# Multi-block network forward pass with gated linear attention, Fourier mixing, feed-forward

A Trainium2 kernel in raw Bass, and a series of changes to it. Each change is traced through the code, then its result is given.

The kernel streams weight blocks through two slots: SP loads them, ACT and DVE split each into a high and a low part, and PE multiplies the parts in three products. The attention phase runs 16 heads as a pipeline in which PE projects head `i` while PE, ACT and DVE scan head `j`, sharing eight PSUM banks and single copies of `Q`, `K`, `V`, `KT` and `states`. Later phases do Fourier mixing, gated feed-forward layers in column groups of 8, 8 and 6, and a convolution and recurrence mix. Each engine runs its own instruction stream, and counting semaphores such as `pe_scan`, `act_scan`, `dve_scan` and `acc_free` order them, with waits written as iteration times signals per iteration plus a position. `phase_over` joins PE, ACT and DVE between phases.

## The inputs

The reference program's inputs, by name, type and shape:

~~~text
x: float32 [1, 512, 1024]
c: float32 [1, 1024]
ctx: float32 [1, 256, 1024]
c_ctx: float32 [1024]
ada_w: float32 [2, 1024, 3072]
ada_b: float32 [2, 3072]
norm_g: float32 [2, 1024]
hg_w_in: float32 [1, 1024, 10240]
hg_lb_logits: float32 [2, 2, 2048]
hg_norm_g: float32 [1, 128]
hg_w_out: float32 [1, 2048, 1024]
ft_w_in: float32 [1, 1024, 4096]
ft_w_out: float32 [1, 2048, 1024]
final_g: float32 [1024]
meta_tokens_2: float32 [16, 1024]
ffn1_norm_2: float32 [1, 1024]
ffn1_w_gu_2: float32 [1, 1024, 5632]
ffn1_w_down_2: float32 [1, 2816, 1024]
mix_norm_2: float32 [1, 1024]
w_in_2: float32 [1, 1024, 6144]
b_in_2: float32 [1, 6144]
rnn_conv_w_2: float32 [1, 4, 1024]
rnn_conv_b_2: float32 [1, 1024]
rg_w_a_2: float32 [1, 4, 256, 256]
rg_b_a_2: float32 [1, 1024]
rg_w_x_2: float32 [1, 4, 256, 256]
rg_b_x_2: float32 [1, 1024]
rg_lambda_2: float32 [1, 1024]
rnn_w_proj_2: float32 [1, 1024, 1024]
conv_dw_w_2: float32 [1, 31, 1024]
conv_dw_b_2: float32 [1, 1024]
conv_ln_g_2: float32 [1, 1024]
conv_ln_b_2: float32 [1, 1024]
conv_w_proj_2: float32 [1, 1024, 1024]
conv_b_proj_2: float32 [1, 1024]
w_out_2: float32 [1, 1024, 1024]
ffn2_norm_2: float32 [1, 1024]
ffn2_w_gu_2: float32 [1, 1024, 5632]
ffn2_w_down_2: float32 [1, 2816, 1024]
final_norm_2: float32 [1024]
~~~

## The kernel

This version passes the check below. Parts that the changes do not touch are left out, as marked.

~~~python
from contextlib import ExitStack
import numpy as np
import concourse.bass as bass
from concourse import mybir
F32 = mybir.dt.float32
F32R = mybir.dt.float32r
I32 = mybir.dt.int32
ALU = mybir.AluOpType
ACT = mybir.ActivationFunctionType
ds = bass.ds
P = 128
D = 1024
KD = D // P
E = 2048
HEADS = E // P
T = 512
TT = T // P
TC = 256
CT = TC // P
TA = TC + T
AT = TA // P
GROUPS = 8
META = 16
TM = META + T
HALF = TM // 2
DFF = 2816
FT = DFF // P
FF_GROUPS = (8, 8, 6)
DW = 31
RW = 4
EPS = 1e-6
LEVELS = 7
BLK = KD * P
BF = 258
# ... lines 35 to 39 left out
VEC = {}
# ... lines 41 to 44 left out
NVEC = _at
PER = {"head": 25, "mix": 80}
ORDER = ((0, 1, 2, 3, 4), (1, 0, 5, 4, 3))
class Own:
    def __init__(self, eng, sem):
        self.eng, self.sem, self.base, self.i, self.per, self.n = eng, sem, 0, 0, 0, 0
    def mark(self, instruction):
        instruction.then_inc(self.sem, 1)
        self.n += 1
    def wait(self):
        self.eng.wait_ge(self.sem, self.i * self.per + self.base + self.n)
    def link(self, instruction):
        self.mark(instruction)
        self.wait()
    def enter(self, i, per):
        self.base += self.n
        self.n, self.i, self.per = 0, i, per
    def leave(self, trips):
        assert self.n == self.per, f"{self.sem.name}: {self.n} signals an iteration, not {self.per}"
        self.base += trips * self.per
        self.n, self.i, self.per = 0, 0, 0
class Region:
    def __init__(self, nc, start):
        self.nc, self.at, self.start = nc, start, start
    def take(self, name, shape, dt=F32):
        size = int(np.prod(shape[1:])) * 4
        tensor = self.nc.alloc_sbuf_tensor_at(name, shape, dt, offset=self.at)
        self.at += (size + 31) // 32 * 32
        return tensor
    def over(self):
        return Region(self.nc, self.at)
def halves(ap):
    return ap.rearrange("p (a b) -> p a b", a=2)
def program(nc, wts, x_in, ctx_in, meta_in, vec_in, mask_in, ident_in, dft_in, chan_in, out):
    nblocks = wts.shape[0]
    with ExitStack() as top:
        def sem(name):
            return top.enter_context(nc.semaphore(name))
# ... lines 83 to 116 left out
        Q = h.take("Q", [P, 2, T])
        K = h.take("K", [P, 2, TA])
        ksum = h.take("ksum", [P, T])
        f_tree = h.take("f_tree", [P, 2, TA])
        V = h.take("V", [P, AT, P])
        KT = h.take("KT", [P, 4, P])
        ST = h.take("ST", [P, TT, P])
# ... lines 124 to 158 left out
        yst = mk.take("yst", [P, 2, T])
        rr, ii = mk.take("rr", [P, 2, TM]), mk.take("ii", [P, 2, TM])
        pp, dd = mk.take("pp", [P, 2, TM]), n2["tmp"][:, 0]
        m = m.over()
        mg_hi, mg_lo = m.take("mg_hi", [P, KD, T], F32R), m.take("mg_lo", [P, KD, T], F32R)
# ... lines 164 to 166 left out
        ps = top.enter_context(nc.psum_tensor("ps", [P, 8, T], F32))
        w_loaded = [sem(f"w_loaded{s}") for s in range(2)]
        hi_ready = [sem(f"hi_ready{s}") for s in range(2)]
        lo_ready = [sem(f"lo_ready{s}") for s in range(2)]
        w_used = [sem(f"w_used{s}") for s in range(2)]
        phase_over = sem("phase_over")
        vec_in_s, x_in_s, xc_in_s, const_in_s, dft_in_s, chan_in_s, x1_in_s, meta_in_s, out_s = [
            sem(n) for n in ("vec_loaded", "x_loaded", "ctx_loaded", "const_loaded", "dft_loaded",
                             "chan_loaded", "x1_loaded", "meta_loaded", "out_stored")]
        ident_in_s = sem("ident_loaded")
        consts_set = sem("consts_set")
        small = {e: sem(f"small_{e}") for e in ("act", "dve")}
        own_s = {e: sem(f"own_{e}") for e in ("act", "dve")}
        ada_done = sem("ada_done")
        acc_free = sem("acc_free")
        pe_scan, act_scan, dve_scan = sem("pe_scan"), sem("act_scan"), sem("dve_scan")
        PE_SCAN, ACT_SCAN, DVE_SCAN = 18, 8, 14
        def residual_sems(tag):
            return {k: sem(f"{tag}_{k}") for k in ("res", "sq", "add")}
        def norm_sems(tag):
            return {k: sem(f"{tag}_{k}") for k in ("sum", "mean", "root", "tmp", "hi", "lo")}
        N0, N0C, N1, NFIN, NF1, NMIX, NF2, NOUT = [
            norm_sems(t) for t in ("n0", "n0c", "n1", "nfin", "nf1", "nmix", "nf2", "nout")]
        R0, R0C, RC, RF, RA, RD1, RM, RD2 = [
            residual_sems(t) for t in ("r0", "r0c", "rc", "rf", "ra", "rd1", "rm", "rd2")]
        ada_c = sem("ada_c")
        ft_acc, pe_ft, act_ft, dve_ft = sem("ft_acc"), sem("pe_ft"), sem("act_ft"), sem("dve_ft")
        dft_split = {e: sem(f"dft_split_{e}") for e in ("act", "dve")}
        ffn = {t: {k: sem(f"{t}_{k}") for k in ("gate", "up", "hi", "lo")}
               for t in ("f1a", "f1b", "f1c", "f2a", "f2b", "f2c")}
        RP = {t: residual_sems(t) for t in ("f1a", "f1b", "f2a", "f2b")}
        mx_acc, mx_act, mx_dve = sem("mx_acc"), sem("mx_act"), sem("mx_dve")
        ln_pe, ln_act, ln_dve = sem("ln_pe"), sem("ln_act"), sem("ln_dve")
        mg_dve, mg_act = sem("mg_dve"), sem("mg_act")
        def col(name, j, n=1):
            return vec[:, ds(VEC[name] + j, n)]
        def row(t, j):
            return t[:, j] if isinstance(j, int) else t[:, ds(j, 1)].rearrange("p a n -> p (a n)")
        def rate(j):
            return rgc[:, 6:8].rearrange("p a k -> p (a k)")[:, ds(j, 1)]
        class Stream:
            def __init__(self):
                self.base, self.i, self.per = 0, 0, 0
            def enter(self, i, per):
                self.i, self.per = i, per
            def leave(self, trips):
                self.base += trips * self.per
                self.i = self.per = 0
            def slot(self, k):
                return k % 2, self.i * (self.per // 2) + (self.base // 2 + k // 2)
            def wait_done(self, eng, k):
                s, use = self.slot(k)
                eng.wait_ge(w_used[s], use + 2)
        block = top.enter_context(nc.Block())
        @block.sync
        def _(sp):
            with sp.Fori(0, nblocks // 2) as i:
                for s in range(2):
                    sp.wait_ge(lo_ready[s], i + 1)
                    sp.dma_start(w_raw[:, s], wts[ds(i * 2 + s, 1)].rearrange("a p n -> p (a n)")
                                 ).then_inc(w_loaded[s], 16)
        @block.gpsimd
        def _(pool):
# ... lines 230 to 239 left out
            pool.dma_start(hb[:, :, 0:META], meta_in).then_inc(meta_in_s, 16)
            pool.wait_ge(NOUT["lo"], KD)
            pool.dma_start(out, fin[:]).then_inc(out_s, 16)
            pool.wait_ge(out_s, 16)
        @block.tensor
        def _(pe):
            st = Stream()
            over = [0]
            def phase_end():
                over[0] += 1
                pe.drain().then_inc(phase_over, 1)
                pe.wait_ge(phase_over, 3 * over[0])
            def three(outs, whi, wlo, xhi, xlo, start, stop):
                for n, (w, x) in enumerate(((whi, xhi), (whi, xlo), (wlo, xhi))):
                    for o, xp in zip(outs, x):
                        last = nc.tensor.matmul(o, w, xp, start=start and n == 0,
                                                stop=stop and n == 2)
                return last
            def take(k):
                s, use = st.slot(k)
                pe.wait_ge(lo_ready[s], use + 2)
                return s
            def tiles(s, outs, xs, ks, start, stop, first=0):
                for n, k in enumerate(ks):
                    c = slice((first + n) * P, (first + n + 1) * P)
                    last = three(outs, w_hi[:, s, c], w_lo[:, s, c], *xs(k),
                                 start=start and n == 0, stop=stop and n == len(ks) - 1)
                return last
            def whole(hi, lo, a=0, b=T):
                return lambda k: ([hi[:, k, a:b]], [lo[:, k, a:b]])
            def halved(hi, lo):
                return lambda k: ([hi[:, k, 0:HALF], hi[:, k, HALF:TM]],
                                  [lo[:, k, 0:HALF], lo[:, k, HALF:TM]])
            def bank2(b):
                return [ps[:, b, 0:HALF], ps[:, b + 1, 0:HALF]]
# ... lines 275 to 286 left out
            with pe.Fori(0, KD) as i:
                st.enter(i, 2)
                for k in range(2):
                    s = take(k)
                    o = ps[:, 7, ds(i * 4 + 2 * k, 2)]
                    tiles(s, [o], whole(c_hi, c_lo, 0, 2), range(KD), True, True).then_inc(w_used[s], 1)
            st.leave(KD)
            mean(N0, T, st_sum[:, 0])
            pe.wait_ge(N0["root"], 1)
            mean(N0C, TC, st_sum[:, 1])
            pe.wait_ge(N0C["lo"], KD)
            pe.wait_ge(ident_in_s, 16)
            phase_end()
            def tile(t):
                return slice(t * P, (t + 1) * P)
            def halves_of(ap, n, half):
                return ap.rearrange("p (m h n) -> p m h n", h=2, n=n)[:, :, half]
            def pe_head(i, j):
                def free(k):
                    pe.wait_ge(acc_free, i * 6 + (k + 1))
                def project(k, part):
                    if i is None:
# ... lines 309 to 317 left out
                            last.then_inc(w_used[k % 2], 1)
                    elif part == "c":
                        tiles(k % 2, [ps[:, c, 0:TC]], whole(hc_hi, hc_lo, 0, TC), range(8), True, True
                              ).then_inc(w_used[k % 2], 1)
                    else:
                        s = take(k)
                        free(k)
                        tiles(s, [ps[:, c, 0:2]], whole(c_hi, c_lo, 0, 2), range(8), True, True
                              ).then_inc(w_used[s], 1)
                def dve(n):
                    pe.wait_ge(dve_scan, j * DVE_SCAN + n)
                def act(n):
                    pe.wait_ge(act_scan, j * ACT_SCAN + n)
                def turn_v(ts):
                    if j is None:
                        return
                    if len(ts) == TT:
                        pe.wait_ge(acc_free, j * 6 + 6)
                    else:
                        act(1)
                    for n, t in enumerate(ts):
                        last = nc.tensor.transpose(ps[:, 6, tile(n)], v_st[:, tile(t)], ident[:])
                    last.then_inc(pe_scan, 1)
                def diagonal():
                    if j is None:
# ... lines 343 to 348 left out
                def level(l):
# ... lines 350 to 353 left out
                        for d in range(2):
                            last = nc.tensor.matmul(
                                halves_of(ps[:, 5 - l % 2, tile(t)], 2 ** l, 1 - d),
                                K[:, d, tile(CT + t)], halves_of(Q[:, d, tile(t)], 2 ** l, 1 - d),
                                start=True, stop=True)
                    last.then_inc(pe_scan, 1)
                def steps(g_):
                    return [(n, d) for n in range(2 * g_, min(2 * g_ + 2, 5)) for d in range(2)]
                def turn_k(g_):
                    if j is None:
                        return
                    dve(8)
                    act(2 + g_)
                    for x, (n, d) in enumerate(steps(g_)):
                        last = nc.tensor.transpose(ps[:, 6, tile(x)], K[:, d, tile(ORDER[d][n])], ident[:])
                    last.then_inc(pe_scan, 1)
                def outer(g_):
                    if j is None:
                        return
                    act(3 + g_)
                    dve((8, 9, 10)[g_])
                    for x, (n, d) in enumerate(steps(g_)):
                        last = nc.tensor.matmul(ps[:, 4 + g_ % 2, tile(x)], KT[:, x], V[:, ORDER[d][n]],
                                                start=True, stop=True)
                    last.then_inc(pe_scan, 1)
                def output():
                    if j is None:
                        return
                    dve(12)
                    for t in range(TT):
                        o = ps[:, 7, tile(t)]
                        nc.tensor.matmul(o, V[:, CT + t], ST[:, t], start=True, stop=False)
                        nc.tensor.matmul(o, states[:, 1 + t, 0], Q[:, 0, tile(t)], start=False, stop=False)
                        last = nc.tensor.matmul(o, states[:, 4 - t, 1], Q[:, 1, tile(t)], start=False, stop=True)
                    last.then_inc(pe_scan, 1)
                def norm():
                    if j is None:
                        return
                    act(6)
                    nc.tensor.matmul(ps[:, 5], ones_h[:], osq[:], start=True, stop=True).then_inc(pe_scan, 1)
                project(0, "a"); turn_v(range(CT, AT)); project(0, "b"); diagonal(); level(0)
# ... lines 395 to 401 left out
            st.leave(1)
            with pe.Fori(0, HEADS - 1) as j:
                st.enter(j, 6)
                pe_head(j + 1, j)
            st.leave(HEADS - 1)
            pe_head(None, HEADS - 1)
            pe.wait_ge(dve_scan, HEADS * DVE_SCAN)
            phase_end()
            with pe.Fori(0, KD) as i:
# ... lines 411 to 423 left out
            mean(N1, T, n1["sum"][:, 0])
            pe.wait_ge(N1["lo"], KD)
            pe.wait_ge(dft_split["dve"], 2)
            phase_end()
# ... lines 428 to 472 left out
            def residual(R, trips, nb, xs, n, nk=KD):
                with pe.Fori(0, trips) as i:
                    st.enter(i, 2 * nb)
                    for a in range(2):
                        o = bank2(2 * a) if n == TM else [ps[:, 2 * a]]
                        for q in range(nb):
                            s = take(a * nb + q)
                            if q == 0:
                                pe.wait_ge(R["res"], i * 2 + (a + 1))
                            tiles(s, o, xs, range(q * KD, q * KD + nk), q == 0, q == nb - 1
                                  ).then_inc(w_used[s], 1)
                st.leave(trips)
# ... lines 485 to 488 left out
            def feed_forward(tags, N, last_tag, n):
                xs = halved(n_hi, n_lo) if n == TM else whole(n_hi, n_lo, META, TM)
                hs = halved(hid_hi, hid_lo) if n == TM else whole(hid_hi, hid_lo, META, TM)
                pe.wait_ge(N["lo"], KD)
                for tag, count in zip(tags, FF_GROUPS):
                    S = ffn[tag]
                    with pe.Fori(0, count) as i:
                        st.enter(i, 2)
                        for k, reader in ((0, "gate"), (1, "up")):
                            s = take(k)
                            pe.wait_ge(S[reader], i + 1)
                            o = bank2(2 * k) if n == TM else [ps[:, 2 * k]]
                            tiles(s, o, xs, range(KD), True, True).then_inc(w_used[s], 1)
                    st.leave(count)
                    pe.wait_ge(S["lo"], count + 1)
                    R = RP.get(tag, last_tag)
                    residual(R, KD // 2, 1, hs, n, count)
                    pe.wait_ge(R["res"], KD + 2)
            feed_forward(("f1a", "f1b", "f1c"), NF1, RD1, TM)
            mean(NMIX, TM, n2["sum"][:, 0])
            pe.wait_ge(NMIX["lo"], KD)
            phase_end()
            with pe.Fori(0, KD // 2) as i:
                st.enter(i, 14)
                for k in range(12):
                    s = take(k)
                    pe.wait_ge(mx_acc, i * 14 + (k + 1 if k else 2))
# ... lines 516 to 553 left out
        def _(act):
# ... lines 555 to 558 left out
            def phase_end():
                over[0] += 1
                act.drain().then_inc(phase_over, 1)
                act.wait_ge(phase_over, 3 * over[0])
            def cut(k):
                s, use = st.slot(k)
                act.wait_ge(w_loaded[s], use * 16 + 16)
                act.wait_ge(w_used[s], use + 1)
                run(w_hi[:, s], w_raw[:, s], ACT.Copy).then_inc(hi_ready[s], 1)
            def after(k):
                st.wait_done(act, k)
                cut(k + 2)
            def root(N, acc, rt_):
                act.wait_ge(N["mean"], 1)
                run(rt_, acc, ACT.Sqrt, bias=eps[:]).then_inc(N["root"], 1)
            def norm_hi(N, hi, tmp, shift):
                for k in range(KD):
                    act.wait_ge(N["tmp"], k + 1)
                    run(hi(k), tmp(k), ACT.Identity, bias=shift(k)).then_inc(N["hi"], 1)
            def squares(R, src, sq):
                for k in range(KD):
                    if k:
                        act.wait_ge(R["add"], k)
                    run(sq, src(k), ACT.Square).then_inc(R["sq"], 1)
            def square_one(R, m_, src, sq, credit):
                act.wait_ge(R["res"], m_ + (1 + credit))
                act.wait_ge(R["add"], m_ + 2)
                run(sq, src, ACT.Square).then_inc(R["sq"], 1)
            for sem_ in (acc_free, ada_c, ft_acc, mx_acc):
                act.sem_inc(sem_, 2)
            for tag in ffn:
                act.sem_inc(ffn[tag]["gate"], 1)
            act.wait_ge(vec_in_s, 16)
            run(csil[:], vec[:, VEC["c"]:VEC["c"] + 2 * KD].rearrange("p (k n) -> p k n", n=2), ACT.Silu
                ).then_inc(small["act"], 1)
            act.wait_ge(small["act"], 1)
            run(c_hi[:], csil[:], ACT.Copy).then_inc(small["act"], 1)
            act.wait_ge(consts_set, 2)
            run(lbt[:, 1:3], lbt[:, 1:3], ACT.Exp).then_inc(small["act"], 1)
            act.wait_ge(consts_set, 3)
            run(rgc[:, 1], rgc[:, 0], ACT.Exp, scale=-1.0).then_inc(small["act"], 1)
            cut(0)
            cut(1)
# ... lines 602 to 613 left out
            norm_hi(N0, lambda k: h_hi[:, k], lambda k: st_tmp[:, k % 2], lambda k: ada0[:, k, 0:1])
            act.wait_ge(N0["lo"], KD)
            root(N0C, ps[:, 6, 0:TC], st_sq[:, 0:TC])
            norm_hi(N0C, lambda k: hc_hi[:, k], lambda k: st_tmp[:, k % 2, 0:TC], lambda k: ada0[:, k, 1:2])
            phase_end()
            def act_head(i, j):
                def pe(n):
                    act.wait_ge(pe_scan, j * PE_SCAN + n)
                def dve(n):
                    act.wait_ge(dve_scan, j * DVE_SCAN + n)
                def stage(k):
                    if i is None:
                        return
                    after(k)
                    a, c = ps[:, k % 2], ps[:, 2 + k % 2]
                    if k == 0:
                        if j is not None:
                            pe(2)
                        run(q_st[:], a, ACT.Silu).then_inc(acc_free, 1)
                    elif k < 3:
                        if j is not None:
                            dve(2)
                        run(f_st[:, k - 1, TC:TA], a, ACT.Sigmoid)
                        run(f_st[:, k - 1, 0:TC], c[:, 0:TC], ACT.Sigmoid).then_inc(acc_free, 1)
                    elif k == 3:
                        if j is not None:
                            pe(5)
                        run(v_st[:, TC:TA], a, ACT.Copy)
                        run(v_st[:, 0:TC], c[:, 0:TC], ACT.Copy).then_inc(acc_free, 1)
                    elif k == 4:
                        if j is not None:
                            dve(1)
                        run(z_st[:], a, ACT.Silu).then_inc(acc_free, 1)
                    else:
                        run(row(ada1, i), c[:, 0:2], ACT.Identity, bias=col("ada_b1", i)).then_inc(acc_free, 1)
                def copy(n, dst, src):
                    if j is not None:
                        pe(n)
                        run(dst, src, ACT.Copy).then_inc(act_scan, 1)
                def squares_of_output():
                    if j is not None:
                        pe(17)
                        run(osq[:], ps[:, 7], ACT.Square).then_inc(act_scan, 1)
                def finish():
                    if j is not None:
                        pe(18)
                        run(rt[:], ps[:, 5], ACT.Sqrt, bias=eps[:]).then_inc(act_scan, 1)
                        dve(13)
                        run(row(y_hi, j), ytmp[:], ACT.Copy).then_inc(act_scan, 1)
                copy(1, V[:, CT:AT].rearrange("p t v -> p (t v)"), ps[:, 6])
                stage(0)
                copy(5, V[:, 0:CT].rearrange("p t v -> p (t v)"), ps[:, 6, 0:TC])
                stage(1)
                stage(2)
                kt = KT[:].rearrange("p t v -> p (t v)")
                copy(11, kt, ps[:, 6])
                copy(13, kt, ps[:, 6])
                stage(3)
                copy(15, kt[:, 0:2 * P], ps[:, 6, 0:2 * P])
                stage(4)
# ... lines 674 to 678 left out
            st.leave(1)
            with act.Fori(0, HEADS - 1) as j:
                st.enter(j, 6)
                act_head(j + 1, j)
            st.leave(HEADS - 1)
            act_head(None, HEADS - 1)
            phase_end()
            with act.Fori(0, KD) as i:
# ... lines 687 to 704 left out
                def pe(n):
                    act.wait_ge(pe_ft, j * 5 + n)
                def dve(n):
                    act.wait_ge(dve_ft, j * 8 + (n + 1))
                def stage(k):
                    if i is None:
                        return
                    if j is not None:
                        if k < 2:
                            pe(1)
                        else:
                            dve(5 + 2 * (k - 2))
                    if k < 2:
                        run(u_st[:, k], ps[:, k % 2], ACT.Copy).then_inc(ft_acc, 1)
                    else:
                        run(zf_st[:, k - 2], ps[:, k % 2], ACT.Silu).then_inc(ft_acc, 1)
                def hi(n, dst, src):
                    if j is not None:
                        pe(n)
                        run(dst, src, ACT.Copy).then_inc(act_ft, 1)
# ... lines 725 to 757 left out
            def residual(R, trips, nb, src, sq, sums, ahead=True):
                def one(i):
                    for a in range(2):
                        for q in range(nb):
                            if ahead or not isinstance(i, int):
                                after(a * nb + q)
                        if sums:
                            square_one(R, i * 2 + a, src(i * 2 + a), sq, 2)
                if ahead:
                    with act.Fori(0, trips) as i:
                        st.enter(i, 2 * nb)
                        one(i)
                    st.leave(trips)
                else:
                    with act.Fori(0, trips - 1) as i:
                        st.enter(i, 2 * nb)
                        one(i)
                    st.leave(trips - 1)
                    one_last = trips - 1
                    for a in range(2):
                        if sums:
                            square_one(R, one_last * 2 + a, src(one_last * 2 + a), sq, 2)
# ... lines 780 to 797 left out
            def feed_forward(tags, last_R, n, last):
                c0 = TM - n
                for tag, count in zip(tags, FF_GROUPS):
                    S = ffn[tag]
                    with act.Fori(0, count) as i:
                        st.enter(i, 2)
                        after(0)
# ... lines 805 to 810 left out
                        run(row(hid_hi, i)[:, c0:TM], hid[:, 0:n], ACT.Copy).then_inc(S["hi"], 1)
                    st.leave(count)
                    final = tag == tags[-1]
                    residual(last_R if final else RP[tag], KD // 2, 1,
                             lambda m_: row(hb, m_)[:, c0:TM], n2["sq"][:, 0, 0:n], final,
                             not (final and last))
            block_norm(NF1, TM)
            feed_forward(("f1a", "f1b", "f1c"), RD1, TM, False)
            block_norm(NMIX, TM)
            phase_end()
            with act.Fori(0, KD // 2) as i:
                st.enter(i, 14)
                own.enter(i, 2)
                def out_of(k, dst, func, bias):
                    n = TM if k < 6 else T
                    b0 = 2 * (k % 2)
                    acc = ps[:, b0:b0 + 2, 0:HALF] if n == TM else ps[:, b0]
                    run(halves(dst) if n == TM else dst, acc, func, bias=bias).then_inc(mx_acc, 1)
                def b_in(kind, a):
                    return col("b_in", i * 2 + (kind * KD + a))
                def dve(n):
                    act.wait_ge(mx_dve, i * 12 + n)
                for a in range(2):
                    after(a)
                    out_of(a, xpad[:, a, RW - 1:RW - 1 + TM], ACT.Identity, b_in(0, a))
# ... lines 836 to 854 left out
                after(12)
                for a in range(2):
                    last = run(halves(rr[:, a]), ps[:, 4 + 2 * a:6 + 2 * a, 0:HALF], ACT.Sigmoid,
                               bias=col("b_a", i * 2 + a))
                last.then_inc(mx_acc, 1)
                after(13)
                for a in range(2):
                    last = run(halves(ii[:, a]), ps[:, 2 * a:2 * a + 2, 0:HALF], ACT.Sigmoid,
                               bias=col("b_x", i * 2 + a))
                last.then_inc(mx_acc, 1)
                act.wait_ge(mx_acc, i * 14 + 16)
                for a in range(2):
                    own.link(run(pp[:, a], rr[:, a], ACT.Tanh, scale=rate(i * 2 + (KD + a))))
                    run(rr[:, a], rr[:, a], ACT.Exp, scale=rate(i * 2 + a)).then_inc(mx_act, 1)
                for a in range(2):
                    dve(7 + a)
                    run(pp[:, a], pp[:, a], ACT.Sqrt).then_inc(mx_act, 1)
                for a in range(2):
                    dve(9 + a)
                    run(row(a_hi, i * 2 + a), yst[:, a], ACT.Copy).then_inc(mx_act, 1)
            st.leave(KD // 2)
            own.leave(KD // 2)
            phase_end()
            act.wait_ge(ln_pe, 1)
            for k in range(KD):
                act.wait_ge(ln_dve, 2 + k)
                run(n2["sq"][:, 0, 0:T], cv[:, k], ACT.Square).then_inc(ln_act, 1)
            act.wait_ge(ln_dve, 2 + KD)
            act.wait_ge(ln_pe, 2)
            run(n2["sq"][:, 0, 0:T], ps[:, 7], ACT.Sqrt, bias=eps[:]).then_inc(ln_act, 1)
            for k in range(KD):
                act.wait_ge(ln_dve, 3 + KD + 2 * k)
                run(cv[:, k], cv[:, k], ACT.Silu, bias=col("ln_b", k)).then_inc(ln_act, 1)
                act.wait_ge(ln_act, KD + 2 + 2 * k)
# ... lines 889 to 905 left out
        def _(dve):
# ... lines 907 to 909 left out
            v = nc.vector
            tt, ts, stt = v.tensor_tensor, v.tensor_scalar, v.scalar_tensor_tensor
            def phase_end():
                over[0] += 1
                dve.drain().then_inc(phase_over, 1)
                dve.wait_ge(phase_over, 3 * over[0])
            def cut(k):
                s, use = st.slot(k)
                dve.wait_ge(hi_ready[s], use + 1)
                tt(w_lo[:, s], w_raw[:, s], w_hi[:, s].bitcast(F32), ALU.subtract).then_inc(lo_ready[s], 1)
            def after(k):
                cut(k + 2)
            def sum_squares(R, n, acc, sq):
                for k in range(n):
# ... lines 924 to 927 left out
                    else:
                        v.tensor_copy(acc, sq).then_inc(R["add"], 1)
            def norm_apply(N, src, gain, shift, tmp, rt_, hi, lo):
                dve.wait_ge(N["root"], 1)
                own.link(v.reciprocal(rt_, rt_))
                for k in range(KD + 1):
                    if k < KD:
                        if k > 1:
                            dve.wait_ge(N["lo"], k - 1)
                        stt(tmp(k), src(k), gain(k), rt_, ALU.mult, ALU.mult).then_inc(N["tmp"], 1)
                    if k:
                        dve.wait_ge(N["hi"], k)
                        stt(lo(k - 1), tmp(k - 1), shift(k - 1), hi(k - 1).bitcast(F32), ALU.add, ALU.subtract
                            ).then_inc(N["lo"], 1)
            def open_sums(R, acc, sq):
                v.memset(acc, 0.0).then_inc(R["add"], 1)
                v.memset(sq, 0.0).then_inc(R["sq"], 1)
            def add_square(R, m_, acc, sq):
                dve.wait_ge(R["sq"], m_ + 1)
                dve.wait_ge(R["add"], m_ + 1)
                tt(acc, acc, sq, ALU.add).then_inc(R["add"], 1)
            def close_sums(R, N, acc, sq):
                dve.wait_ge(R["sq"], KD + 1)
                dve.wait_ge(R["add"], KD + 1)
                tt(acc, acc, sq, ALU.add).then_inc(N["sum"], 1)
# ... lines 953 to 968 left out
            own.link(tt(lbt[:, 0], lb[:, 0], lb[:, 1], ALU.max))
            tt(lbt[:, 1:3], lb, lbt[:, 0:1].broadcast_to([P, 2, 2 * HEADS]), ALU.subtract).then_inc(consts_set, 1)
            lam = vec[:, VEC["lam"]:VEC["lam"] + KD]
            own.link(ts(rgc[:, 0], lam, -1.0, None, ALU.mult))
# ... lines 973 to 991 left out
            own.link(stt(p_, p_, 1.0, w, ALU.add, ALU.mult))
            own.link(ts(rgc[:, 5], lam, -1.0, 0.0, ALU.mult, ALU.max))
            own.link(stt(p_, p_, 2.0, rgc[:, 5], ALU.mult, ALU.add))
            ts(rgc[:, 6], p_, -8.0, None, ALU.mult)
            own.mark(ts(rgc[:, 7], p_, 8.0, None, ALU.mult))
            sum_squares(R0, KD, st_sum[:, 0], st_sq[:])
            dve.wait_ge(R0["add"], KD)
            sum_squares(R0C, KD, st_sum[:, 1, 0:TC], st_sq[:, 0:TC])
            dve.wait_ge(R0C["add"], KD)
            dve.sem_inc(N0["sum"], 1)
            dve.sem_inc(N0C["sum"], 1)
            with dve.Fori(0, KD) as i:
                st.enter(i, 2)
# ... lines 1005 to 1012 left out
            for n in range(2):
                own.mark(stt(scale[:, n], ada0[:, 8:16, n:n + 1].rearrange("p k n -> p (k n)"), 1.0, g0,
                             ALU.add, ALU.mult))
            own.wait()
            norm_apply(N0, lambda k: x0[:, k], lambda k: scale[:, 0, k:k + 1], lambda k: ada0[:, k, 0:1],
                       lambda k: st_tmp[:, k % 2], st_sq[:], lambda k: h_hi[:, k], lambda k: h_lo[:, k])
            norm_apply(N0C, lambda k: xc[:, k], lambda k: scale[:, 1, k:k + 1], lambda k: ada0[:, k, 1:2],
                       lambda k: st_tmp[:, k % 2, 0:TC], st_sq[:, 0:TC], lambda k: hc_hi[:, k], lambda k: hc_lo[:, k])
            dve.wait_ge(const_in_s, 16)
            phase_end()
            def tree(l):
                if l == 0:
                    return f_st[:]
                at = TA - (TA >> (l - 1))
                return f_tree[:, :, at:at + (TA >> l)]
            def dve_head(i, j):
                def pe(n):
                    dve.wait_ge(pe_scan, j * PE_SCAN + n)
                def mine(n):
                    dve.wait_ge(dve_scan, j * DVE_SCAN + n)
                def next_block(k):
                    if i is not None:
                        after(k)
                def prepare():
                    dve.wait_ge(acc_free, j * 6 + 7)
                    for d in range(2):
                        own.mark(ts(f_st[:, d], f_st[:, d], lbt[:, 5, ds(j + d * HEADS, 1)],
                                    lbt[:, 4, ds(j + d * HEADS, 1)], ALU.mult, ALU.add))
                    own.wait()
                    own.mark(ts(K[:], f_st[:], -1.0, 1.0, ALU.mult, ALU.add))
                    tt(Q[:], q_st[:].unsqueeze(1).broadcast_to([P, 2, T]), f_st[:, :, TC:TA], ALU.mult)
                    v.tensor_copy(z_cur[:], z_st[:])
                    own.wait()
                    tt(ksum[:], K[:, 0, TC:TA], K[:, 1, TC:TA], ALU.add).then_inc(dve_scan, 1)
                def place(l, bank, signal=False):
                    last = v.copy_predicated(ST[:], masks[:, l].unsqueeze(1).broadcast_to([P, TT, P]),
                                             ps[:, bank].rearrange("p (t s) -> p t s", t=TT))
                    if signal:
                        last.then_inc(dve_scan, 1)
                    else:
                        own.mark(last)
                def merge(l):
                    n = 2 ** l
                    prev = tree(l).rearrange("p d (m h) -> p d m h", h=2)
                    if l == 0:
                        pe(2)
                    own.mark(tt(tree(l + 1), prev[:, :, :, 0], prev[:, :, :, 1], ALU.mult))
                    if l == 0:
                        place(LEVELS, 4)
                    own.wait()
                    pe((3, 4, 6, 7, 8, 9, 10)[l])
                    mine(1 + l)
                    for t, t0, size in ((Q, TC, T), (K, 0, TA)):
                        for d in range(2):
# ... lines 1067 to 1072 left out
                    place(l, 5 - l % 2, l == LEVELS - 1)
                def passed(g_):
                    pe((12, 14, 16)[g_])
                    whole_tile = tree(LEVELS)
                    acc = ps[:, 4 + g_ % 2].rearrange("p (x c) -> p x c", c=P)
                    for x, n in enumerate(range(2 * g_, min(2 * g_ + 2, 5))):
                        if n == 0:
                            own.mark(v.tensor_copy(states[:, 0], acc[:, 0:2]))
                        else:
                            if x or g_ == 0:
                                own.wait()
                            for d in range(2):
# ... lines 1085 to 1091 left out
                def finish():
                    dve.wait_ge(act_scan, j * ACT_SCAN + 7)
                    own.link(v.reciprocal(rt[:], rt[:]))
                    own.link(stt(ytmp[:], ps[:, 7], col("hg_g", 0), rt[:], ALU.mult, ALU.mult))
                    tt(ytmp[:], ytmp[:], z_cur[:], ALU.mult).then_inc(dve_scan, 1)
                    dve.wait_ge(act_scan, j * ACT_SCAN + 8)
                    tt(row(y_lo, j), ytmp[:], row(y_hi, j).bitcast(F32), ALU.subtract).then_inc(dve_scan, 1)
                if j is None:
# ... lines 1100 to 1160 left out
            def dve_group(i, j):
                def lo(n, dst, src, hi):
                    if j is not None:
                        dve.wait_ge(act_ft, j * 8 + n)
                        tt(dst, src, hi.bitcast(F32), ALU.subtract).then_inc(dve_ft, 1)
                def next_block(k):
                    if i is not None:
                        after(k)
# ... lines 1169 to 1202 left out
            def residual(R, trips, nb, out_row, factor, n, sums, N=None, ahead=True):
                if sums:
                    open_sums(R, *sums)
                def one(i, cuts):
                    for a in range(2):
                        for q in range(nb):
                            if cuts:
                                after(a * nb + q)
                        st.wait_done(dve, a * nb + nb - 1)
                        r_ = out_row(i * 2 + a)
                        acc = ps[:, 2 * a:2 * a + 2, 0:HALF] if n == TM else ps[:, 2 * a]
                        r_ = halves(r_) if n == TM else r_
                        stt(r_, acc, factor(i * 2 + a), r_, ALU.mult, ALU.add).then_inc(R["res"], 1)
                        if sums:
                            add_square(R, i * 2 + a, *sums)
                n_loop = trips if ahead else trips - 1
                with dve.Fori(0, n_loop) as i:
                    st.enter(i, 2 * nb)
                    one(i, True)
                st.leave(n_loop)
                if not ahead:
                    st.enter(0, 2 * nb)
                    one(trips - 1, False)
                    st.leave(1)
                if sums:
                    close_sums(R, N, *sums)
# ... lines 1229 to 1240 left out
            def block_norm(N, name, n):
                c0 = TM - n
                norm_apply(N, lambda k: hb[:, k, c0:TM], lambda k: col(name, k), lambda k: zero[:],
                           lambda k: n2["tmp"][:, k % 2, 0:n], n2["sq"][:, 0, 0:n],
                           lambda k: n_hi[:, k, c0:TM], lambda k: n_lo[:, k, c0:TM])
            def feed_forward(tags, last_R, N, n, last):
                c0 = TM - n
                for tag, count in zip(tags, FF_GROUPS):
                    S = ffn[tag]
                    with dve.Fori(0, count) as i:
# ... lines 1251 to 1254 left out
                        dve.wait_ge(S["gate"], i + 2)
                        dve.wait_ge(S["lo"], i + 1)
                        acc = ps[:, 2:4, 0:HALF] if n == TM else ps[:, 2]
                        a, b_ = (halves(hid[:]), halves(sg[:])) if n == TM else (hid[:, 0:n], sg[:, 0:n])
                        tt(a, acc, b_, ALU.mult).then_inc(S["up"], 1)
                        dve.wait_ge(S["hi"], i + 1)
                        tt(row(hid_lo, i)[:, c0:TM], hid[:, 0:n], row(hid_hi, i)[:, c0:TM].bitcast(F32),
                           ALU.subtract).then_inc(S["lo"], 1)
                    st.leave(count)
                    final = tag == tags[-1]
# ... lines 1265 to 1273 left out
            with dve.Fori(0, KD // 2) as i:
                st.enter(i, 14)
                own.enter(i, PER["mix"])
                def staged(k):
                    dve.wait_ge(mx_acc, i * 14 + (k + 3))
                def mine(n):
                    dve.wait_ge(mx_dve, i * 12 + n)
                def actv(n):
                    dve.wait_ge(mx_act, i * 8 + n)
# ... lines 1283 to 1290 left out
                def product(a):
                    staged(3 + 2 * a)
                    tt(vpad[:, DW - 1:DW - 1 + TM], gvs[:], ggs[:], ALU.mult).then_inc(mx_dve, 1)
                    mine(5 + a)
# ... lines 1295 to 1327 left out
                for a in range(2):
# ... lines 1329 to 1332 left out
                    own.link(stt(pp[:, a], pp[:, a], 2.0, dd[:], ALU.mult, ALU.mult))
                    ts(pp[:, a], pp[:, a], 2.0 ** -100, None, ALU.max).then_inc(mx_dve, 1)
                for a in range(2):
                    actv(5 + a)
                    own.link(tt(ii[:, a], ii[:, a], pp[:, a], ALU.mult))
                    own.link(v.tensor_tensor_scan(pp[:, a], rr[:, a], ii[:, a], 0.0, ALU.mult, ALU.add))
                    tt(yst[:, a], yst[:, a], pp[:, a, META:TM], ALU.mult).then_inc(mx_dve, 1)
                for a in range(2):
                    actv(7 + a)
# ... lines 1342 to 1394 left out
            for k in range(KD):
                stt(fin[:, k], hb[:, k, META:TM], col("out_g", k), n2["sq"][:, 0, 0:T], ALU.mult, ALU.mult
                    ).then_inc(NOUT["lo"], 1)
def _cols(a):
    return np.asarray(a).reshape(-1, P).T
# ... lines 1400 to 1463 left out
def _turned(a):
    a = np.asarray(a)
    return np.ascontiguousarray(a.reshape(a.shape[0], KD, P).transpose(2, 1, 0))
# ... lines 1467 to 1479 left out
def kernel(**inputs):
# ... lines 1481 to 1489 left out
    for name, a in given.items():
        arrays[f"in_{name}_dram"] = a
        args.append(nc.dram_tensor(f"in_{name}_dram", a.shape, mybir.dt.from_np(a.dtype), kind="ExternalInput").ap())
    args.append(nc.dram_tensor("out_0_dram", (P, KD, T), F32, kind="ExternalOutput").ap())
# ... lines 1494 to 1497 left out
~~~

## The check

Each version is built for the chip and then run in the instruction-level simulator with its race detector on. The run must end, and the outputs must be finite and agree with the reference within bounds. A version can fail by a data race (a PSUM bank conflict among them), a semaphore race, a deadlock, NaN or inf, wrong values, a read of memory that it has not written, or a refusal by the build. The simulator fills memory that was never written with NaN and refuses most reads of bytes that still belong to an earlier tile.

## Change 1, to the kernel above

~~~diff
--- before.py
+++ after.py
@@ -363,7 +363,8 @@
                     if j is None:
                         return
                     dve(8)
-                    act(2 + g_)
+                    if g_:
+                        act(2 + g_)
                     for x, (n, d) in enumerate(steps(g_)):
                         last = nc.tensor.transpose(ps[:, 6, tile(x)], K[:, d, tile(ORDER[d][n])], ident[:])
                     last.then_inc(pe_scan, 1)
~~~

The change makes `turn_k` skip its wait on `act_scan` for group 0, keeping `dve(8)` there and both waits for later groups. Two things are to be checked: whether the ACT copy of `ps[:, 6, 0:TC]` into `V[:, 0:CT]` has finished, in every head including the last, before `turn_k(0)` writes `ps[:, 6]`, and whether `outer(0)` reads `KT` and `V` only after their copies.

The second `turn_v` call writes `ps[:, 6]` and gives `pe_scan` 5 of its head. ACT's `copy(5, ...)` then reads `ps[:, 6, 0:TC]` and gives `act_scan` 2 when it completes. `turn_k(0)` writes four tiles, the whole of bank 6. In the last head its remaining wait is `dve_scan` 15 * 14 + 8 = 218.

That count comes from DVE's `merge` calls, which follow PE through `pe((3, 4, 6, 7, 8, 9, 10)[l])`. The chain runs from PE to DVE and back; ACT's copy is a side branch, started by `pe_scan` 275 and reported by `act_scan` 122. In `act_head(None, HEADS - 1)` each `stage` returns at once, so no `acc_free` signal reports it either. PE may therefore write bank 6 while ACT reads it, which the Trainium skill's PSUM page calls a collision.

`outer(0)` still has `act(3)`. ACT signals `copy(1, ...)`, `copy(5, ...)` and `copy(11, kt, ps[:, 6])` once each, so 3 means `V` and `KT` are both copied. The break is the unordered access to bank 6.

Verdict: it fails with a data race.

Result: the version failed with a data race.

~~~text
PsumBankConflict: PSUM bank conflict (core 0): PE WRITE(ps) and the earlier Activation READ(ps) both use PSUM bank 6, partitions 0-31, and nothing orders them: the earlier instruction is Activation instruction #418 and engine PE is only synchronized with Activation instructions through #417. Two engines may not access one 2048-byte PSUM bank within the same 32-partition quadrant at the same time, reads included and whether or not their bytes overlap (here partitions 0-127 on Activation and 0-127 on PE): the bank is one single-ported RAM per partition and the hardware does not arbitrate. On trn2 the NEFF runs to completion and NRT reports TRAINIUM_NC_ERROR_TYPE_PSUM_COLLISION (NRT_EXEC_COMPLETED_WITH_ERR, code 1004), a colliding read can return corrupted data and a colliding Activation or DVE write is mostly dropped; measured for every pairing of a PE write, an Activation read or write and a DVE read or write in one block, clean across quadrants and across banks. Order the two with a semaphore wait, or put them on different banks. (neuron-cc's scheduler fences such pairs, in a pass concourse does not run; Tile serializes the accesses to each PSUM bank.)
[cut]
~~~

## Change 2, to the kernel above

~~~diff
--- before.py
+++ after.py
@@ -820,7 +820,6 @@
             phase_end()
             with act.Fori(0, KD // 2) as i:
                 st.enter(i, 14)
-                own.enter(i, 2)
                 def out_of(k, dst, func, bias):
                     n = TM if k < 6 else T
                     b0 = 2 * (k % 2)
@@ -864,7 +863,7 @@
                 last.then_inc(mx_acc, 1)
                 act.wait_ge(mx_acc, i * 14 + 16)
                 for a in range(2):
-                    own.link(run(pp[:, a], rr[:, a], ACT.Tanh, scale=rate(i * 2 + (KD + a))))
+                    run(pp[:, a], rr[:, a], ACT.Tanh, scale=rate(i * 2 + (KD + a)))
                     run(rr[:, a], rr[:, a], ACT.Exp, scale=rate(i * 2 + a)).then_inc(mx_act, 1)
                 for a in range(2):
                     dve(7 + a)
@@ -873,7 +872,6 @@
                     dve(9 + a)
                     run(row(a_hi, i * 2 + a), yst[:, a], ACT.Copy).then_inc(mx_act, 1)
             st.leave(KD // 2)
-            own.leave(KD // 2)
             phase_end()
             act.wait_ge(ln_pe, 1)
             for k in range(KD):
~~~

The change removes the `own` signal and wait after ACT's Tanh in the mix loop, with the loop's `own.enter` and `own.leave`. Two things are to be checked: whether the Exp that overwrites `rr[:, a]` is ordered after the Tanh's read of it, and whether DVE's use of `pp[:, a]`, gated by `mx_act`, is ordered after the Tanh's write.

Tanh reads `rr[:, a]` and writes `pp[:, a]`; Exp then reads and writes `rr[:, a]`. Both run on ACT, behind `act.wait_ge(mx_acc, i * 14 + 16)`, which counts 2 credits and all 14 signals of the iteration, so the Sigmoids have completed. The Trainium skill's SBUF page gives ACT one read and one write port, and its TensorE page calls ACT's queue strict FIFO. Tanh's reads pass the port before Exp's, and Exp writes an element only after reading it. Here, where Exp itself reads exactly `rr[:, a]` and overwrites it in place, the overwrite likely does not overtake the read.

Of the 8 `mx_act` signals, DVE awaits Sqrt as `actv(5 + a)` and Copy as `actv(7 + a)`, so the two Exps give 3 and 4. Tanh's writes to `pp[:, a]` leave through the single write port before Exp's, and the signal sits on Exp itself, firing at its completion. Count `3 + a` therefore covers the Tanh.

`own.leave` asserted two signals an iteration, so the two Tanh links were all of them. With links, `enter` and `leave` gone together, ACT's `own` count still equals the signals given.

Verdict: it passes the check.

Result: the version passed the check.

## Change 3, to the kernel above

~~~diff
--- before.py
+++ after.py
@@ -180,7 +180,9 @@
         ada_done = sem("ada_done")
         acc_free = sem("acc_free")
         pe_scan, act_scan, dve_scan = sem("pe_scan"), sem("act_scan"), sem("dve_scan")
-        PE_SCAN, ACT_SCAN, DVE_SCAN = 18, 8, 14
+        PE_SCAN, ACT_SCAN, DVE_SCAN = 18, 8, 13
+        gates_ready = sem("gates_ready")
+        z_taken = sem("z_taken")
         def residual_sems(tag):
             return {k: sem(f"{tag}_{k}") for k in ("res", "sq", "add")}
         def norm_sems(tag):
~~~

The change lowers `DVE_SCAN` from 14 to 13 and declares two semaphores, `gates_ready` and `z_taken`. Two things are to be checked: whether the number of `dve_scan` signals DVE gives in each head equals `DVE_SCAN`, so that waits in later heads name the intended instruction, and whether PE's wait for `HEADS * DVE_SCAN` is met only after the last `y_lo` row is written.

DVE's `finish` gives signal 13 with the `ytmp` product, which ACT awaits as `dve(13)`, and signal 14 with the `y_lo` row. A head gives 14, while `DVE_SCAN` is 13. `merge(0)` awaits `pe(3)`, the signal of `level(0)`, before it goes on to the signal after `ksum`, so of its head's `dve_scan` signals `level(0)` can await only the first. In head 1 that wait is 13 + 1 = 14, already met by head 0's `y_lo`; the `ksum` of head 1 is the 15th.

`level(0)` of head 1 can therefore read `K[:, d, tile(CT + t)]` before `prepare` fills it. DVE's `ts(K[:], f_st[:], -1.0, 1.0, ALU.mult, ALU.add)` stands behind `acc_free` 13 and DVE's own signals, which do not report those matmuls. The read of `K` and the write of `K` are unordered.

PE's closing wait asks for 16 * 13 = 208 of 224 signals. Since 14 * 14 + 12 = 208, it is met in the fifteenth head, before the last `y_lo` row. This wait lies behind the loop, and the `phase_end` after it still holds PE until DVE's drain, so `K` in head 1 breaks first.

Verdict: it fails with a data race.

Result: the version failed with a data race.

~~~text
RaceCondition: Single-core race (core 0)
WRITE(K_83) without proper synchronization with prior op READ(K_83) which is PE instruction #950, but this WRITE is only synchronized with PE instructions through #917.
Prior Instruction I-563 :  PE Matmult wait:S[dve_scan]>=R[PE_tmp_555] out=[dt.float32@ps_set+2561:[[4096, 128], [2, 64]]] in=[dt.float32@Q_82_set+1:[[1024, 128], [2, 64]], dt.float32@K_83_set+256:[[1536, 128], [1, 128]]] start_tensor_calc=True stop_tensor_calc=True tile_size=(128, 128) tile_position=(0, 0) 
[cut]
~~~
